# A change to a kernel

A Trainium2 kernel in raw Bass. Each change is traced through the code before it is run; then its result is given, and at the end why.

## The inputs

From the reference program:

~~~python
D_MODEL = 1024
BATCH = 1
SEQ = 512
DEPTH = 2
CHUNK = 64
N_A_LAYERS = DEPTH // 2
N_B_LAYERS = DEPTH - N_A_LAYERS
MLA_HEADS = 8
Q_LORA = 384
KV_LORA = 256
NOPE_DIM = 128
ROPE_DIM = 64
V_DIM = 128
ROPE_THETA = 10000.0
Q_BLOCK = 128
B_HEADS = 16
B_HEAD_DIM = 64
LEFT_CHUNKS = 8
BAND = (LEFT_CHUNKS + 1) * CHUNK
MAX_REL = 256
REL_TABLE = MAX_REL + CHUNK
D_FF = -(-8 * D_MODEL // (3 * 256)) * 256
EPS = 1e-6
DEPTH_2 = 1
N_HEADS = 8
HEAD_DIM = 64
N_KV_GROUPS = 2
HEADS_PER_GROUP = N_HEADS // N_KV_GROUPS
ATTN_WIDTH = N_HEADS * HEAD_DIM
KV_WIDTH = N_KV_GROUPS * HEAD_DIM
CMP_BLOCK = 32
CMP_STRIDE = 16
CMP_HIDDEN = 128
SEL_BLOCK = 64
SEL_TOP = 16
WINDOW = 512
Q_CHUNK = 64
FORCE_BONUS = 1.0e4
NEG_INF = -1.0e30
CONV_CH = 512
CONV_WIDTH = 31
FFN_DIM = 2816
FFN_CONV_WIDTH = 3
NORM_EPS = 1e-6
IN_SIZES = (ATTN_WIDTH, KV_WIDTH, KV_WIDTH, KV_WIDTH, KV_WIDTH, KV_WIDTH, KV_WIDTH,
            3 * N_HEADS, 2 * CONV_CH, 2 * D_MODEL)
N_IN = sum(IN_SIZES)
def setup_inputs(seed=0):
    out = dict(first_inputs(seed))
    for name, value in second_inputs(seed + 1).items():
        if name != "x":
            out[name + "_2"] = value
    return out
def setup_inputs(seed=0):
    import zlib
    import numpy as np
    out = dict(_drawn_inputs(seed))
    spreads = {}
    factors = {'norm1_g_2': 4.783,
     'cmp_pe_k_2': 8.0,
     'cmp_pe_v_2': 7.585,
     'cmp_k_w1_2': 5.377,
     'cmp_k_w2_2': 5.47,
     'conv_dw_b_2': 8.0,
     'conv_ln_g_2': 5.845,
     'conv_ln_b_2': 22.098,
     'norm2_g_2': 2.827,
     'ffn_dw_b_2': 7.447}
    for name, (base, spread) in spreads.items():
        noise = np.random.default_rng([zlib.crc32(name.encode()), seed]).standard_normal(out[name].shape)
        drawn = base * np.exp(spread * noise) if base else spread * noise
        out[name] = __import__('jax').numpy.asarray(drawn.astype(out[name].dtype))
    for name, factor in factors.items():
        out[name] = (out[name] * factor).astype(out[name].dtype)
    return out
~~~

## The kernel

This version passes the check below. Parts that the changes do not touch are left out, as marked.

~~~python
import numpy as np
import concourse.bass as bass
from concourse import mybir
from concourse.alu_op_type import AluOpType as ALU
F32 = mybir.dt.float32
F32R = mybir.dt.float32r
I32 = mybir.dt.int32
ACT = mybir.ActivationFunctionType
AX = mybir.AxisListType
P = 128
T = 512
D = 1024
KD = D // P
FF = 2816
KF = FF // P
QL, KVL = 384, 256
HEADS_A, NOPE, ROPE = 8, 128, 64
PAIRS_B = 8
PAIRS_C = 4
QT = T // P
# ... lines 21 to 27 left out
HUGE = 3.0e38
# ... lines 29 to 31 left out
    at = 0
# ... lines 33 to 44 left out
        for half in range(2):
# ... lines 46 to 93 left out
        for half in range(2):
# ... lines 95 to 109 left out
    at, where = 0, {}
# ... lines 111 to 122 left out
def shape_constants():
    c = np.zeros((P, N_CONST), np.float32)
    def put(name, a):
        at, n = CONST_AT[name]
# ... lines 127 to 140 left out
    half = ROPE // 2
# ... lines 142 to 145 left out
class Signal:
    def __init__(self, nc, name, unit=1):
        self.sem, self.unit, self.value, self.after, self.known = nc.alloc_semaphore(name), unit, 0, {}, False
    def done(self, *keys):
        self.value += self.unit
        for key in keys:
            self.after[key] = self.value
        return self.sem, self.unit
    def at(self, key):
        return self.sem, self.after[key] if self.known else 1
# ... lines 156 to 158 left out
    def wait_ge(self, sem, value):
        return self
    def then_inc(self, sem, value):
        return self
# ... lines 163 to 166 left out
def build(nc, x_in, pos_in, stream, gains_in, consts_in, rel_in, w1_in, out):
    n_units = weight_units(None)[0]
    KB = 1024
    def sb(name, shape, offset, dt=F32):
        return nc.alloc_sbuf_tensor_at(name, shape, dt, offset=offset)
    X = 16512
    HH, HL = X + 16 * KB, X + 32 * KB
    WR = X + 48 * KB
    Y = WR + 24 * KB
    R = Y + 16 * KB
    C = R + 88 * KB
    x = sb("x", [P, KD, T], X)
    hh = sb("hh", [P, KD, T], HH, F32R)
    hl = sb("hl", [P, KD, T], HL, F32R)
    raw = [sb(f"raw{j}", [P, 1024], WR + 4 * KB * j) for j in range(2)]
    whi = [sb(f"whi{j}", [P, 1024], WR + 8 * KB + 4 * KB * j, F32R) for j in range(2)]
    wlo = [sb(f"wlo{j}", [P, 1024], WR + 16 * KB + 4 * KB * j, F32R) for j in range(2)]
# ... lines 184 to 203 left out
    h2h = sb("h2h", [P, KD, T], R2, F32R)
    h2l = sb("h2l", [P, KD, T], R2 + 16 * KB, F32R)
    R3 = R2 + 32 * KB
    qB = [sb(f"qB{b}", [P, T], R3 + 2 * KB * b) for b in range(2)]
    kB = [sb(f"kB{b}", [P, T], R3 + 4 * KB + 2 * KB * b) for b in range(2)]
    vB = [sb(f"vB{b}", [P, QT, P], R3 + 8 * KB + 2 * KB * b) for b in range(2)]
# ... lines 210 to 224 left out
    tmp = [sb(f"tmp{j}", [P, T], C + 2 * KB * j) for j in range(8)]
    rs = [sb(f"rs{j}", [P, T], C + 16 * KB + 2 * KB * ((j + 2) % 3)) for j in range(3)]
    C2 = C + 22 * KB
    n_fixed = CONST_AT["maskA"][0]
    cst = sb("cst", [P, n_fixed], C2)
# ... lines 230 to 233 left out
    stat = sb("stat", [P, 64], C3)
# ... lines 235 to 243 left out
    bank = [nc.alloc_psum_tensor(f"bank{j}", [P, T], F32) for j in range(8)]
    def cc(name, a=0, n=None):
        o, w = CONST_AT[name]
        return cst[:, o + a:o + a + (w if n is None else n)]
    def gg(name, k=0, n=1):
        return gn[:, GAIN_AT[name][0] + k:GAIN_AT[name][0] + k + n]
    ident, ones = cc("ident"), cc("ones")
# ... lines 251 to 257 left out
    out_put = Signal(nc, "out_stored", 16)
    w_hi, w_lo = Signal(nc, "weight_high"), Signal(nc, "weight_low")
    proj, summed = Signal(nc, "projected"), Signal(nc, "summed")
    scored, turned, mixed = Signal(nc, "scored"), Signal(nc, "transposed"), Signal(nc, "mixed")
    high, squared, expd = Signal(nc, "high_part"), Signal(nc, "squared"), Signal(nc, "exponent")
    spread, made = Signal(nc, "transposed_copied"), Signal(nc, "function_applied")
    evicted, low, stats = Signal(nc, "evicted"), Signal(nc, "low_part"), Signal(nc, "statistic")
    normed, joined, formed = Signal(nc, "normalised"), Signal(nc, "joined"), Signal(nc, "vector_formed")
    every = raw_in + x_got + bias_got + w1_got + [
# ... lines 267 to 272 stand in the diff
            e.dma_start(raw[u % 2][:, :], stream[u, :, :]).then_inc(*raw_in[u % 2].done(u))
    def round_unit(e):
        u = turn["act"]
        turn["act"] += 1
# ... lines 277 to 289 stand in the diff
        turn["pe"] += 1
# ... lines 291 to 297 stand in the diff
    def project(e, bk, hb, lb, key, ks=KD):
        u = next_unit(e)
        for k in range(ks):
            mm = product(e, u, k, bank[bk][:, :], hb[:, k, :], lb[:, k, :], k == 0, k == ks - 1)
        mm.then_inc(*proj.done(key, ("unit", u)))
    SPOT = {0: (0, 0), 2: (0, 128), 1: (1, 0), 3: (2, 0)}
    ORDER = (0, 2, 1, 3)
    PO = {0: 0, 1: 128, 2: 384, 3: 768}
    GROUPS = ((0, (0, 2)), (1, (1,)), (2, (3,)))
    def W(t):
        return (t + 1) * P
    def pe_scores(e, g, n, pieces):
        b, tiles = GROUPS[g]
        for t in tiles:
            for i, (qf, kf) in enumerate(pieces):
# ... lines 313 to 315 left out
    def dve_min(e, n, t, pb, st, bias, scale):
        b, c = SPOT[t]
        e.tensor_tensor_reduce(out=pb[:, PO[t]:PO[t] + W(t)], in0=bank[b][:, c:c + W(t)], in1=bias[:, T - W(t):T],
                               scale=-scale, scalar=HUGE, op0=ALU.add, op1=ALU.min,
                               accum_out=stat[:, st + t:st + t + 1]).then_inc(*stats.done((n, "min", t)))
# ... lines 321 to 328 left out
    def act_exp(e, n, pb, st):
        for t in ORDER:
            r = pb[:, PO[t]:PO[t] + W(t)]
            e.wait_ge(*stats.at((n, "min", t)))
            e.activation(r, r, ACT.Exp, scale=-1.0, bias=stat[:, st + t:st + t + 1],
                         accum_out=stat[:, st + 4 + t:st + 5 + t]).then_inc(*expd.done((n, t)))
    def dve_normalise(e, n, pb, st, gate=None):
        r = stat[:, st + 8:st + 12]
        e.wait_ge(*expd.at((n, ORDER[-1])))
        e.reciprocal(r, stat[:, st + 4:st + 8]).then_inc(*stats.done((n, "inv")))
        e.wait_ge(*stats.at((n, "inv")))
        if gate is not None:
            e.tensor_tensor(r, r, gate, ALU.mult).then_inc(*stats.done((n, "gated")))
            e.wait_ge(*stats.at((n, "gated")))
# ... lines 343 to 365 left out
    def pe_times_v(e, n, vf, r0, r1, first=True, last=True):
# ... lines 367 to 371 left out
    def pe_token_major(e, n, src, banks=(5, 6)):
# ... lines 373 to 384 left out
    def dve_scale(e, bk, r, dst, key):
        e.tensor_tensor(dst, bank[bk][:, :], r[:, :], ALU.mult).then_inc(*evicted.done(key))
    def act_square(e, dst, src, key):
        e.activation(dst[:, :], src, ACT.Square).then_inc(*squared.done(key))
    def pe_sum(e, bk, src, first, last, key):
        e.matmul(bank[bk][:, :], ones, src, start=first, stop=last).then_inc(*summed.done(key))
    def dve_mean(e, r, bk, n, key):
        e.wait_ge(*summed.at(key))
        e.tensor_scalar(r[:, :], bank[bk][:, :], 1.0 / n, EPS, ALU.mult, ALU.add).then_inc(*stats.done((key, "mean")))
    def act_root(e, r, key):
        e.wait_ge(*stats.at((key, "mean")))
        e.activation(r[:, :], r[:, :], ACT.Sqrt).then_inc(*made.done((key, "root")))
    def dve_inverse(e, r, key):
        e.wait_ge(*made.at((key, "root")))
        e.reciprocal(r[:, :], r[:, :]).then_inc(*stats.done((key, "inv")))
    def dve_low(e, lo, src, gain, hi, key):
        e.wait_ge(*high.at(key))
        e.scalar_tensor_tensor(lo, src, gain, hi.bitcast(F32), ALU.mult, ALU.subtract).then_inc(*low.done(key))
# ... lines 403 to 416 left out
            op = e.tensor_scalar(ang[:, :], ang[:, :], cc("inv"), None, ALU.mult)
        elif n in (2, 9):
            op = e.tensor_scalar(kk_[:, :], ang[:, :], float(1.0 / TWO_PI), 0.0 if n == 2 else 0.25, ALU.mult, ALU.add)
        elif n in (3, 10):
            op = e.tensor_scalar(kk_[:, :], kk_[:, :], MAGIC, None, ALU.add)
        elif n in (4, 11):
            op = e.tensor_scalar(kk_[:, :], kk_[:, :], -MAGIC, None, ALU.add)
        elif n in (5, 12):
            op = e.scalar_tensor_tensor(rr[:, :], kk_[:, :], -c1, ang[:, :], ALU.mult, ALU.add)
        elif n in (6, 13):
            op = e.scalar_tensor_tensor(rr[:, :], kk_[:, :], -c2, rr[:, :], ALU.mult, ALU.add)
        elif n in (7, 14):
# ... lines 429 to 701 left out
    def mla_dve(e):
# ... lines 703 to 706 left out
        dve_mean(e, rs[2], 7, KVL, ("a", 4))
        dve_inverse(e, rs[2], ("a", 4))
        e.wait_ge(*stats.at((("a", 4), "inv")))
# ... lines 710 to 712 left out
        for p in range(NA):
# ... lines 714 to 716 left out
                mla_unit_dve(e, 0, p + 1)
            mla_probs_dve(e, p, 1)
            dve_normalise(e, ("A", p, 1), probsA[1], 16)
            if more:
                mla_unit_dve(e, 1, p + 1)
            mla_out_dve(e, p, 0)
            if more:
                mla_unit_dve(e, 2, p + 1)
                mla_probs_dve(e, p + 1, 0)
# ... lines 726 to 732 stand in the diff
            e.wait_ge(*formed.at((key, "sq", m - 1)))
        e.tensor_tensor(tmp[7][:, :], tmp[7][:, :], tmp[m % 2][:, :], ALU.add).then_inc(*formed.done((key, "sq", m)))
    def square_tile(e, key, m, src):
        if m >= 3:
# ... lines 737 to 756 stand in the diff
        e.wait_ge(*summed.at((key, "tokens")))
        e.activation(stat[:, 12:16], bank[7][:, 0:QT], ACT.Sqrt, scale=1.0 / D, bias=cc("eps"))\
            .then_inc(*made.done((key, "root")))
# ... lines 760 to 768 stand in the diff
            if m >= 2:
                e.wait_ge(*evicted.at((key, m - 2)))
            project(e, m % 2, oh, ol, (key, m))
# ... lines 772 to 782 stand in the diff
            e.tensor_copy(y[:, m, :], bank[m % 2][:, :]).then_inc(*evicted.done((key, m)))
# ... lines 784 to 832 stand in the diff
                if (half, kk) == (0, 0):
                    e.wait_ge(*low.at((key, KF - 2)))
                if (half, kk) == (0, KF // 2 - 1):
                    e.wait_ge(*low.at((key, KF - 1)))
                end = kk == KF // 2 - 1
                for r, m in ([(r, m) for m in range(4) for r in range(2)] if end
                             else [(r, m) for r in range(2) for m in (2, 3, 0, 1)]):
                    if kk == 0 and r == 0 and half == 0 and m < 2:
                        e.wait_ge(*evicted.at((key, ("gate", "up")[m], KF - 1)))
                    mm = product(e, u, 4 * r + m, bank[4 * half + m][:, :], fh[:, 2 * kk + r, :], fl[:, 2 * kk + r, :],
                                 kk == 0 and r == 0, end and r == 1)
                    if end and r == 1:
                        mm.then_inc(*(proj.done((key, "down", 4 * half + m), ("unit", u)) if m == 3
                                      else proj.done((key, "down", 4 * half + m))))
                if not end:
                    mm.then_inc(*proj.done(("unit", u)))
        e.wait_ge(*evicted.at((key, "down", 5)))
# ... lines 850 to 859 stand in the diff
                        e.wait_ge(*(low.at((key, j - 1)) if r else formed.at((key, "product", j - 1))))
                    e.activation(tmp[4 + r][:, :], tmp[2 + r][:, :], ACT.Identity, scale=gg("fdw", (r * KF + j) * 3 + 2),
# ... lines 862 to 874 stand in the diff
                    e.wait_ge(*evicted.at((key, "down", mi)))
# ... lines 876 to 881 stand in the diff
            for r, part in enumerate(("gate", "up")):
                e.wait_ge(*proj.at((key, part, j)))
                if j and not conv:
                    e.wait_ge(*(low.at((key, j - 1)) if r else formed.at((key, "product", j - 1))))
                if j and conv:
                    e.wait_ge(*formed.at((key, part, j - 1)))
                dve_scale(e, b0 + r, rs[0], tmp[2 + r][:, :], (key, part, j))
                if conv:
                    u, acc = tmp[2 + r], tmp[4 + r]
                    e.wait_ge(*made.at((key, part, j)))
                    e.scalar_tensor_tensor(acc[:, 1:T], u[:, 0:T - 1], gg("fdw", (r * KF + j) * 3 + 1), acc[:, 1:T],
                                           ALU.mult, ALU.add).then_inc(*formed.done((key, part, j, 1)))
                    e.wait_ge(*formed.at((key, part, j, 1)))
                    e.scalar_tensor_tensor(acc[:, 2:T], u[:, 0:T - 2], gg("fdw", (r * KF + j) * 3), acc[:, 2:T],
                                           ALU.mult, ALU.add).then_inc(*formed.done((key, part, j)))
            g, u = (tmp[4], tmp[5]) if conv else (tmp[2], tmp[3])
            e.wait_ge(*made.at((key, "silu", j)))
            if conv:
                e.wait_ge(*formed.at((key, "up", j)))
            else:
                e.wait_ge(*evicted.at((key, "up", j)))
            e.tensor_tensor(u[:, :], u[:, :], g[:, :], ALU.mult).then_inc(*formed.done((key, "product", j)))
            e.wait_ge(*formed.at((key, "product", j)))
            e.tensor_scalar(fh[:, j, :], u[:, :], 1.0, None, ALU.mult).then_inc(*formed.done((key, "high", j)))
            e.wait_ge(*formed.at((key, "high", j)))
            e.tensor_tensor(fl[:, j, :], u[:, :], fh[:, j, :].bitcast(F32), ALU.subtract).then_inc(*low.done((key, j)))
        for half in range(2):
            for m in range(4):
                mi = 4 * half + m
                e.wait_ge(*proj.at((key, "down", mi)))
                if conv:
                    e.tensor_tensor(x[:, mi, :], bank[mi][:, :], x[:, mi, :], ALU.add).then_inc(*evicted.done((key, "down", mi)))
                else:
                    e.tensor_copy(y[:, mi, :], bank[mi][:, :]).then_inc(*evicted.done((key, "down", mi)))
# ... lines 916 to 920 left out
    PAIR_SPOT = {(0, 0): (0, 0), (0, 2): (0, P), (0, 1): (4, 0), (0, 3): (1, 0),
                 (1, 0): (2, 0), (1, 2): (2, P), (1, 1): (6, 0), (1, 3): (3, 0)}
    TURNED = (((0, 0),), ((1, 0), (3, 384)), ((2, 0),))
    TURNED_IN = ((0, 1, 4), (2, 3, 7))
    PT_AT = {0: 0, 1: 512, 3: 896, 2: 1024}
    def pair_scores_pe(e, n, qf, kf):
        for t in ORDER:
            for h in range(2):
                bk, c = PAIR_SPOT[h, t]
# ... lines 930 to 932 left out
    def pair_mins_dve(e, n, h, pb, bias, scale):
        st = 16 * h
        for t in ORDER:
            bk, c = PAIR_SPOT[h, t]
            e.wait_ge(*scored.at((n, h, bk)))
            e.tensor_tensor_reduce(out=pb[:, PO[t]:PO[t] + W(t)], in0=bank[bk][:, c:c + W(t)], in1=bias[:, T - W(t):T],
                                   scale=-scale, scalar=HUGE, op0=ALU.add, op1=ALU.min,
                                   accum_out=stat[:, st + t:st + t + 1]).then_inc(*stats.done(((n, h), "min", t)))
    def pair_transposes_pe(e, n, probs):
        e.wait_ge(*stats.at(((n, 1), "min", ORDER[-1])))
        for h in range(2):
            for i, parts in enumerate(TURNED):
                for k, c in parts:
                    bk = TURNED_IN[h][i]
# ... lines 947 to 951 left out
    def pair_spread_act(e, n, PTs):
        for h in range(2):
            for i, (at, w) in enumerate(((0, 512), (512, 512), (1024, 256))):
                e.wait_ge(*turned.at((n, h, i)))
                e.activation(PTs[h][:, at:at + w], bank[TURNED_IN[h][i]][:, 0:w], ACT.Copy).then_inc(*spread.done((n, h, i)))
    def pair_times_v_pe(e, n, vf, PTs, first=True, last=True):
# ... lines 958 to 964 left out
    def load_bias(e, p, h):
        if p:
            e.wait_ge(*stats.at(((("B", p - 1), h), "min", 3)))
        elif h == 0:
            e.wait_ge(*bias_put.at(0))
        e.dma_start(biasB[h][:, :], bias_dram[2 * p + h, :, :]).then_inc(*bias_got[h].done(p))
    def b_values_pe(e, p):
        e.wait_ge(*evicted.at(("vB", p)))
        for t in range(QT):
            mm = e.transpose(bank[5][:, t * P:(t + 1) * P], vtmpB[:, t * P:(t + 1) * P], ident)
        mm.then_inc(*turned.done(("vB", p)))
    def b_values_act(e, p):
        e.wait_ge(*turned.at(("vB", p)))
        e.activation(vB[p % 2][:, :, :], bank[5][:, :].rearrange("p (k c) -> p k c", c=P), ACT.Copy).then_inc(*spread.done(("vB", p)))
    def b_mins_dve(e, p, h):
        e.wait_ge(*bias_got[h].at(p))
        corner = biasB[h][0:CHUNK, T - CHUNK:T]
        e.tensor_scalar(corner, corner, 0.0, MASKED, ALU.mult, ALU.add).then_inc(*formed.done(("B", p, h, "mask")))
        e.wait_ge(*formed.at(("B", p, h, "mask")))
        if p:
# ... lines 985 to 1027 stand in the diff
                project(e, 6, hh, hl, ("kB", p + 1))
                b_values_pe(e, p + 1)
            if p:
                e.wait_ge(*low.at(("B", p - 1)))
            pair_transposes_pe(e, ("B", p), probsB)
            if more:
                e.wait_ge(*spread.at(("vB", p + 1)))
                project(e, 5, h2h, h2l, ("qB", p + 1))
            pair_times_v_pe(e, ("B", p), lambda k, h: vB[p % 2][:, k, 64 * h:64 * h + 64], PTB)
    def b_act(e):
        b_first_act(e)
        for p in range(PAIRS_B):
            more = p + 1 < PAIRS_B
            for h in range(2):
                if p:
                    e.wait_ge(*stats.at((((("B", p - 1), h)), "inv")))
                act_exp(e, (("B", p), h), probsB[h], 16 * h)
# ... lines 1045 to 1049 left out
            if p:
                e.wait_ge(*mixed.at(("B", p - 1)))
# ... lines 1052 to 1055 left out
    def b_dve(e):
        b_first_dve(e)
        for p in range(PAIRS_B):
            more, nb = p + 1 < PAIRS_B, (p + 1) % 2
            b_mins_dve(e, p, 0)
            b_mins_dve(e, p, 1)
            if more:
                e.wait_ge(*proj.at(("vB", p + 1)))
                if p == 0:
                    e.wait_ge(*turned.at(("vB", 0)))
                dve_scale(e, 5, rs[0], vtmpB[:, :], ("vB", p + 1))
            dve_normalise(e, (("B", p), 0), probsB[0], 0)
            dve_normalise(e, (("B", p), 1), probsB[1], 16)
            if more:
                e.wait_ge(*proj.at(("kB", p + 1)))
                dve_scale(e, 6, rs[0], kB[nb][:, :], ("kB", p + 1))
                e.wait_ge(*proj.at(("qB", p + 1)))
                dve_scale(e, 5, rs[0], qB[nb][:, :], ("qB", p + 1))
            e.wait_ge(*mixed.at(("B", p)))
            e.tensor_scalar(oh[:, p, :], bank[7][:, :], 1.0, None, ALU.mult).then_inc(*formed.done(("B", p, "high")))
# ... lines 1076 to 1090 stand in the diff
        e.wait_ge(*evicted.at("g"))
        for t in range(QT):
            mm = e.transpose(bank[5][:, t * P:(t + 1) * P], tmp[7][:, t * P:(t + 1) * P], ident)
        mm.then_inc(*turned.done("g"))
        for s in range(2):
            e.wait_ge(*evicted.at((("za", "zg")[s], 3)))
            project(e, s, hh, hl, ("cmp", s))
        e.wait_ge(*formed.at(("conv", 3)))
        for c in range(4):
            pe_sum(e, 7, zc[:, c, :], c == 0, c == 3, ("zc", c))
        compress_pe(e, 0)
        for c in range(4):
            e.wait_ge(*squared.at(("zc", c)))
            pe_sum(e, 7, tmp[c % 2][:, :], c == 0, c == 3, ("zc2", c))
        compress_pe(e, 1)
        for br in range(2):
            e.wait_ge(*evicted.at(("kd", 0, 1) if br else ("cmp", 0)))
            project(e, 0, hh, hl, ("kd", br))
            e.wait_ge(*evicted.at(("vC", 0) if br else ("cmp", 1)))
            project(e, 1, hh, hl, ("vC", br))
            pe_token_major(e, ("vC", br), tmp[6])
        project(e, 3, hh, hl, ("qC", 0))
        e.wait_ge(*made.at(("hid", 1)))
# ... lines 1114 to 1116 left out
        for g in range(2):
            for h in range(2):
                mm = e.matmul(bank[2][32 * h:32 * h + N_CMP, 64 * g:64 * g + 64],
                              hid[1][:, g * N_CMP:(g + 1) * N_CMP], gg("w2v", 0, 64), start=True, stop=True)
        mm.then_inc(*mixed.done("vc"))
    def compress_pe(e, s):
        name = ("pek", "pev")[s]
        e.wait_ge(*made.at(("kp", s, 3)))
        e.wait_ge(*w1_got[s].at(0))
        if s:
            e.wait_ge(*made.at(("hid", 0)))
# ... lines 1128 to 1130 left out
        for n in range(16):
            mm = e.matmul(bank[2][:, 64:65], w1[s][:, n, :], gg(name, n), start=n == 0, stop=n == 15)
        mm.then_inc(*mixed.done(("cmp", s)))
    def compress_act(e, s):
        e.wait_ge(*evicted.at(("pe", s)))
        e.activation(hid[s][:, 0:2 * N_CMP], bank[2][:, 0:2 * N_CMP], ACT.Gelu_apprx_tanh, bias=stat[:, 60 + s:61 + s])\
            .then_inc(*made.done(("hid", s)))
    def compress_dve(e, s):
        e.wait_ge(*mixed.at(("cmp", s)))
# ... lines 1140 to 1151 stand in the diff
                round_unit(e)
                gate_act(e, 3 * c + j)
        e.wait_ge(*turned.at("g"))
        e.activation(gtok[:, :, :], bank[5][:, :].rearrange("p (k c) -> p k c", c=P)[:, :, 0:24], ACT.Sigmoid)\
            .then_inc(*made.done("gtok"))
        for s in range(2):
            round_unit(e)
            e.wait_ge(*evicted.at(("cmp", s)))
            if s == 0:
                e.wait_ge(*formed.at(("conv", 3)))
            for g in range(2):
                r = slice(64 * g, 64 * g + 64)
                e.activation(kp[s][0:64, g, :], tmp[5 + s][r, :], ACT.Copy).then_inc(*made.done(("kp", s, 2 * g)))
                e.activation(kp[s][64:128, g, 0:T - 1], tmp[5 + s][r, 1:T], ACT.Copy).then_inc(*made.done(("kp", s, 2 * g + 1)))
        compress_act(e, 0)
        for c in range(4):
            e.wait_ge(*formed.at(("centred", c)))
            if c >= 2:
                e.wait_ge(*summed.at(("zc2", c - 2)))
            act_square(e, tmp[c % 2], zc[:, c, :], ("zc", c))
# ... lines 1172 to 1175 left out
        for c in range(4):
            tb = 2 + c % 2
            e.wait_ge(*formed.at(("unit", c)))
            if c >= 2:
                e.wait_ge(*low.at(("z", c - 2)))
            e.activation(tmp[tb][:, :], zc[:, c, :], ACT.Silu, scale=gg("lng", c), bias=gg("lnb", c))\
                .then_inc(*made.done(("z", c)))
            e.wait_ge(*made.at(("z", c)))
            e.activation(oh[:, 4 + c, :], tmp[tb][:, :], ACT.Copy).then_inc(*high.done(("z", c)))
        round_unit(e)
    def branch_act(e, br):
        round_unit(e)
        e.wait_ge(*evicted.at(("kd", br, 0)))
        e.activation(kd[br][0][64:128, :], kd[br][0][0:64, :], ACT.Copy).then_inc(*made.done(("kd", br, 0)))
        e.wait_ge(*evicted.at(("kd", br, 1)))
        e.activation(kd[br][1][0:64, :], kd[br][1][64:128, :], ACT.Copy).then_inc(*made.done(("kd", br, 1)))
# ... lines 1192 to 1206 left out
        e.tensor_tensor(gsig[:, i, :], bank[bk][:, :], rs[0][:, :], ALU.mult).then_inc(*evicted.done(("gate", i)))
# ... lines 1208 to 1253 left out
            e.tensor_tensor(zc[:, c, :], zc[:, c, :], rs[2][:, :], ALU.mult).then_inc(*formed.done(("unit", c)))
# ... lines 1255 to 1302 left out
    def c_normalise_dve(e, n):
# ... lines 1304 to 1306 left out
        gate = gtok[:, :, 3 * h + 1 + br:3 * h + 2 + br].rearrange("p t a -> p (t a)")
# ... lines 1308 to 1322 left out
    def compressed_front_dve(e, p):
# ... lines 1324 to 1345 left out
        gate = gtok[:, :, 6 * p:6 * p + 6].rearrange("p t (e b) -> p t e b", b=3)[:, :, :, 0]
# ... lines 1347 to 1414 left out
    def c_act(e):
        c_first_act(e)
        for n in range(-2, NC_):
            p = n // 4
            if n >= 1:
                e.wait_ge(*mixed.at(("C", n - 1)))
# ... lines 1421 to 1432 left out
            elif n % 4 == 3:
                round_unit(e)
                gate_act(e, 12 + p)
                e.wait_ge(*mixed.at(("C", n)))
                e.activation(oh[:, p, :], bank[7][:, :], ACT.Copy).then_inc(*high.done(("C", p)))
    def c_dve(e):
        c_first_dve(e)
        for n in range(-2, NC_):
# ... lines 1441 to 1447 left out
            elif n + 1 < NC_:
                c_normalise_dve(e, n + 1)
            if n < 0:
                continue
            if n % 4 == 1 and p + 1 < PAIRS_C:
                e.wait_ge(*proj.at(("qC", p + 1)))
                if p:
                    e.wait_ge(*scored.at((("C", 4 * p - 1), 2)))
                dve_scale(e, 3 + (p + 1) % 2, rs[0], qC[(p + 1) % 2][:, :], ("qC", p + 1))
            elif n % 4 == 3:
# ... lines 1458 to 1463 stand in the diff
            u = next_unit(e)
            if m == 0:
                e.wait_ge(*low.at(("C", 3)))
            if m >= 2:
                e.wait_ge(*evicted.at(("conv_br", m - 2)))
            for k in range(4):
                mm = product(e, u, 4 + k, bank[bb][:, :], oh[:, 4 + k, :], ol[:, 4 + k, :], k == 0, k == 3)
            mm.then_inc(*proj.done(("conv_br", m)))
            for k in range(4):
                mm = product(e, u, k, bank[ba][:, :], oh[:, k, :], ol[:, k, :], k == 0, k == 3)
            mm.then_inc(*proj.done(("attn_br", m), ("unit", u)))
        for m in range(KD):
            u = next_unit(e)
# ... lines 1477 to 1509 stand in the diff
            e.wait_ge(*proj.at(("attn_br", m)))
            if m == 0:
                e.wait_ge(*made.at(("gate", 15)))
            e.tensor_tensor(tmp[ta][:, :], bank[ba][:, :], gsig[:, m, :], ALU.mult).then_inc(*evicted.done(("attn_br", m)))
            e.tensor_tensor(tmp[tb][:, :], bank[bb][:, :], gsig[:, 8 + m, :], ALU.mult).then_inc(*evicted.done(("conv_br", m)))
# ... lines 1515 to 1532 stand in the diff
        for k in range(KD):
            e.scalar_tensor_tensor(y[:, k, :], x[:, k, :], gg("final", k), bank[7][:, :], ALU.mult, ALU.mult)\
                .then_inc(*joined.done(("out", k)))
    def final_act(e):
        for k in range(KD):
            e.wait_ge(*joined.at(("out", k)))
            e.dma_start(out_v[:, k, :], y[:, k, :]).then_inc(*out_put.done(k))
        e.wait_ge(*out_put.at(KD - 1))
    def sync_program(e):
        x_v = x_in.rearrange("(k p) t -> p k t", p=P)
        e.dma_start(x[:, 0:4, :], x_v[:, 0:4, :]).then_inc(*x_got[0].done(0))
        e.dma_start(raw[0][:, :], stream[0, :, :]).then_inc(*raw_in[0].done(0))
        e.dma_start(x[:, 4:8, :], x_v[:, 4:8, :]).then_inc(*x_got[1].done(0))
        e.dma_start(raw[1][:, :], stream[1, :, :]).then_inc(*raw_in[1].done(1))
        load_units(e)
    def gpsimd_program(e):
        low_units(e)
    def tensor_program(e):
# ... lines 1551 to 1561 stand in the diff
        ffn_pe(e, "F2", True)
    def scalar_program(e):
        latents_act(e)
        mla_act(e)
        out_act(e, "oA")
        join_act(e, "j0", "fpre0")
        ffn_act(e, "F0", False)
        b_act(e)
        out_act(e, "oB")
        join_act(e, "j2", "fpre1")
        ffn_act(e, "F1", False)
        c_act(e)
        merge_act(e)
        ffn_act(e, "F2", True)
# ... lines 1576 to 1602 left out
    with block:
        @block.sync
        def _(e):
            sync_program(e)
        @block.gpsimd
        def _(e):
            gpsimd_program(e)
        @block.tensor
        def _(e):
            tensor_program(e)
        @block.scalar
        def _(e):
            scalar_program(e)
        @block.vector
        def _(e):
            vector_program(e)
def kernel(**inputs):
# ... lines 1620 to 1654 left out
    args = [nc.dram_tensor(n, v.shape, mybir.dt.from_np(v.dtype), kind="ExternalInput").ap() for n, v in arrays.items()]
    args.append(nc.dram_tensor("out", (D, T), F32, kind="ExternalOutput").ap())
# ... lines 1657 to 1659 left out
~~~

## The check

Each version is built for the chip and then run in the instruction-level simulator with its race detector on. The run must end, and the outputs must be finite and agree with the reference within bounds. A version can fail by a data race, a semaphore race, a deadlock, NaN or inf, wrong values, a read of memory that it has not written, or a refusal by the build. The simulator fills memory that was never written with NaN and refuses most reads of bytes that still belong to an earlier tile. The race detector takes semaphore waits and drains, with what follows from them, as order. Queue order serves between TensorE's matmuls and transposes, except in the row-tile case below; on another engine it does not order a compute instruction's write after an earlier compute instruction's read, whatever the distance. It also counts as data races, when nothing orders them, two engines on one PSUM bank and 32-partition quadrant, reads included; two matmuls from different row tiles of one tiling mode into one bank and quadrant; and two Pool instructions in which different Q7 cores both read or both write the same 16 partitions, the cores being counted from each operand's start partition. A wait on an engine's compute instruction covers its earlier compute instructions. Most reads of SBUF or PSUM bytes last written under another tensor's name are refused, padding included.

## Change 1, to the kernel above

~~~diff
--- before.py
+++ after.py
@@ -267,6 +267,29 @@
         gains_got, consts_got, pos_got, mask_got, rel_got, rel_put, bias_put, out_put, w_hi, w_lo, proj, summed, scored,
         turned, mixed, high, squared, expd, spread, made, evicted, low, stats, normed, joined, formed]
     turn = {}
+    FIRST = {"F0": 26, "B": 92, "F1": 124, "C": 190, "F2": 241}
+    OWN_AT = {"F0": R + 72 * KB, "B": R, "F1": R + 48 * KB, "C": R, "F2": R + 48 * KB}
+    slot, before = [], []
+    last_in = [None, None]
+    for u in range(n_units):
+        own = [n for n in FIRST if u - FIRST[n] in (0, 1)]
+        if own:
+            at = OWN_AT[own[0]] + 8 * KB * (u - FIRST[own[0]])
+            slot.append((sb(f"own_hi{u}", [P, 1024], at, F32R), sb(f"own_lo{u}", [P, 1024], at + 4 * KB, F32R)))
+            before.append(None)
+        else:
+            j = 0 if last_in[0] is None or (last_in[1] is not None and last_in[0] < last_in[1]) else 1
+            slot.append((whi[j], wlo[j]))
+            before.append(last_in[j])
+            last_in[j] = u
+    def own_slot_free(e, u):
+        if u - FIRST["B"] in (0, 1) or u - FIRST["C"] in (0, 1):
+            b = FIRST["B"] if u < FIRST["C"] else FIRST["C"]
+            e.wait_ge(*proj.at(("unit", b - 11 + 1 + 2 * (u - b))))
+        elif u == FIRST["F1"]:
+            e.wait_ge(*proj.at(("qB", PAIRS_B - 1)))
+        elif u == FIRST["F2"]:
+            e.wait_ge(*evicted.at(("conv_br", KD - 1)))
     def load_units(e):
         for u in range(2, n_units):
             e.wait_ge(*w_lo.at(u - 2))
@@ -277,13 +300,14 @@
         if u >= n_units:
             return
         e.wait_ge(*raw_in[u % 2].at(u))
-        if u >= 2:
-            e.wait_ge(*proj.at(("unit", u - 2)))
-        e.activation(whi[u % 2][:, :], raw[u % 2][:, :], ACT.Copy).then_inc(*w_hi.done(u))
+        if before[u] is not None:
+            e.wait_ge(*proj.at(("unit", before[u])))
+        own_slot_free(e, u)
+        e.activation(slot[u][0][:, :], raw[u % 2][:, :], ACT.Copy).then_inc(*w_hi.done(u))
     def low_units(e):
         for u in range(n_units):
             e.wait_ge(*w_hi.at(u))
-            e.tensor_tensor(wlo[u % 2][:, :], raw[u % 2][:, :], whi[u % 2][:, :].bitcast(F32), ALU.subtract)\
+            e.tensor_tensor(slot[u][1][:, :], raw[u % 2][:, :], slot[u][0][:, :].bitcast(F32), ALU.subtract)\
                 .then_inc(*w_lo.done(u))
     def next_unit(e):
         u = turn["pe"]
@@ -291,7 +315,7 @@
         e.wait_ge(*w_lo.at(u))
         return u
     def product(e, u, blk, o, h, l, first, last):
-        wh, wl = (w[u % 2][:, blk * P:(blk + 1) * P] for w in (whi, wlo))
+        wh, wl = (w[:, blk * P:(blk + 1) * P] for w in slot[u])
         e.matmul(o, wh, h, start=first, stop=False)
         e.matmul(o, wh, l, start=False, stop=False)
         return e.matmul(o, wl, h, start=False, stop=last)
@@ -726,7 +750,18 @@
             mla_out_dve(e, p, 1)
     def fill_clock(e, n):
         for _ in range(n):
-            e.matmul(bank[5][:, :], ones, cst[:, 0:T], start=True, stop=True)
+            e.matmul(bank[5][:, 0:P], ones, ident, start=True, stop=True)
+    def token_sums_pe(e, bk, src, first, last):
+        for t in range(QT):
+            mm = e.matmul(bank[bk][:, t:t + 1], src[:, t * P:(t + 1) * P], ones[:, 0:1], start=first and t == 0,
+                          stop=last and t == QT - 1, skip_group_check=True)
+        return mm
+    def spread_tokens_pe(e, bk, key, col):
+        e.wait_ge(*stats.at((key, "tokens")))
+        for t in range(QT):
+            mm = e.matmul(bank[bk][:, t * P:(t + 1) * P], stat[:, col + t:col + t + 1].to_broadcast([P, P]), ident,
+                          start=True, stop=True)
+        mm.then_inc(*summed.done((key, "inverse")))
     def add_square(e, key, m):
         e.wait_ge(*squared.at((key, m)))
         if m > 1:
@@ -737,20 +772,14 @@
             e.wait_ge(*formed.at((key, "sq", m - 2)))
         act_square(e, tmp[m % 2] if m else tmp[7], src, (key, m))
     def token_root_pe(e, key):
+        e.wait_ge(*formed.at((key, "sq", KD - 2)))
+        token_sums_pe(e, 7, tmp[7], True, False)
         fill_clock(e, 2)
-        e.wait_ge(*formed.at((key, "sq", KD - 2)))
-        for t in range(QT):
-            e.matmul(bank[7][:, t:t + 1], tmp[7][:, t * P:(t + 1) * P], ones[:, 0:1], start=t == 0, stop=False,
-                     skip_group_check=True)
         e.wait_ge(*squared.at((key, KD - 1)))
-        for t in range(QT):
-            mm = e.matmul(bank[7][:, t:t + 1], tmp[(KD - 1) % 2][:, t * P:(t + 1) * P], ones[:, 0:1], start=False,
-                          stop=t == QT - 1, skip_group_check=True)
-        mm.then_inc(*summed.done((key, "tokens")))
-        fill_clock(e, 2)
-        e.wait_ge(*formed.at((key, "diagonal")))
-        e.matmul(bank[7][:, :], ones, tmp[7][:, :], start=True, stop=True).then_inc(*summed.done((key, "inverse")))
-        fill_clock(e, 2)
+        token_sums_pe(e, 7, tmp[(KD - 1) % 2], False, True).then_inc(*summed.done((key, "tokens")))
+        fill_clock(e, 3)
+        spread_tokens_pe(e, 7, key, 12)
+        fill_clock(e, 12)
     def token_root_act(e, key, src):
         e.activation(stat[:, 28:29], cc("eps"), ACT.Sqrt).then_inc(*made.done((key, "table")))
         square_tile(e, key, KD - 1, src)
@@ -760,9 +789,6 @@
     def token_root_dve(e, key):
         e.wait_ge(*made.at((key, "root")))
         e.reciprocal(stat[:, 12:16], stat[:, 12:16]).then_inc(*stats.done((key, "tokens")))
-        e.wait_ge(*stats.at((key, "tokens")))
-        e.tensor_tensor(tmp[7][:, :].rearrange("p (t c) -> p t c", t=QT), ident.unsqueeze(1).to_broadcast([P, QT, P]),
-                        stat[:, 12:16].unsqueeze(2).to_broadcast([P, QT, P]), ALU.mult).then_inc(*formed.done((key, "diagonal")))
     def out_pe(e, key):
         e.wait_ge(*low.at(("A", NA - 1, 1) if key == "oA" else ("B", PAIRS_B - 1)))
         for m in range(KD):
@@ -772,11 +798,16 @@
         token_root_pe(e, key)
     def out_act(e, key):
         for m in range(KD):
-            round_unit(e)
-            e.wait_ge(*evicted.at((key, m)))
+            if m == KD - 2:
+                round_unit(e)
+                round_unit(e)
             if m < KD - 1:
+                round_unit(e)
+                e.wait_ge(*evicted.at((key, m)))
                 square_tile(e, key, m, y[:, m, :])
+        e.wait_ge(*evicted.at((key, KD - 1)))
         token_root_act(e, key, y[:, KD - 1, :])
+        round_unit(e)
     def out_dve(e, key):
         for m in range(KD):
             e.wait_ge(*proj.at((key, m)))
@@ -784,49 +815,65 @@
             if m >= 2:
                 add_square(e, key, m - 1)
         token_root_dve(e, key)
-    def join_pe(e, key, bk, out_key):
-        u = next_unit(e)
+    def join_pe(e, key, outs):
+        us = [next_unit(e) for _ in outs]
         for k in range(KD):
-            e.wait_ge(*low.at((key, k)))
-            mm = product(e, u, k, bank[bk][:, :], hh[:, k, :], hl[:, k, :], k == 0, k == KD - 1)
-            if k == KD - 1:
-                mm.then_inc(*proj.done(out_key, ("unit", u)))
+            for i, (u, (bk, out_key, second)) in enumerate(zip(us, outs)):
+                e.wait_ge(*low.at((key, "second", k) if second else (key, k)))
+                h, l = (h2h, h2l) if second else (hh, hl)
+                mm = product(e, u, k, bank[bk][:, :], h[:, k, :], l[:, k, :], k == 0, k == KD - 1)
+                if k == KD - 1:
+                    mm.then_inc(*proj.done(out_key, ("unit", u)))
             e.wait_ge(*squared.at((key, k)))
-            pe_sum(e, 6, tmp[k % 2][:, :], k == 0, k == KD - 1, (key, k))
-    def join_act(e, key, gain):
+            token_sums_pe(e, 6, tmp[k % 2], k == 0, k == KD - 1).then_inc(*summed.done((key, k)))
+    def join_root_pe(e, key):
+        spread_tokens_pe(e, 6, key, 16)
+    def join_act(e, key, gain, second=None):
         for k in range(KD):
             e.wait_ge(*joined.at((key, k)))
             e.activation(hh[:, k, :], x[:, k, :], ACT.Copy, scale=gg(gain, k)).then_inc(*high.done((key, k)))
             if k >= 2:
                 e.wait_ge(*summed.at((key, k - 2)))
             act_square(e, tmp[k % 2], x[:, k, :], (key, k))
-        act_root(e, rs[0], (key, KD - 1))
+            if second:
+                e.activation(h2h[:, k, :], x[:, k, :], ACT.Copy, scale=gg(second, k)).then_inc(*high.done((key, "second", k)))
+        e.wait_ge(*summed.at((key, KD - 1)))
+        e.activation(stat[:, 16:20], bank[6][:, 0:QT], ACT.Sqrt, scale=1.0 / D, bias=cc("eps"))\
+            .then_inc(*made.done((key, "root")))
+        e.wait_ge(*summed.at((key, "inverse")))
+        e.activation(rs[0][:, :], bank[6][:, :], ACT.Copy).then_inc(*made.done((key, "inv")))
     def join_tile(e, key, post, k):
         tb = 2 + k % 4
         e.tensor_tensor(tmp[tb][:, :], y[:, k, :], bank[7][:, :], ALU.mult).then_inc(*formed.done((key, "scaled", k)))
         e.wait_ge(*formed.at((key, "scaled", k)))
         e.scalar_tensor_tensor(x[:, k, :], tmp[tb][:, :], gg(post, k), x[:, k, :], ALU.mult, ALU.add)\
             .then_inc(*joined.done((key, k)))
-    def join_dve(e, key, before, post, gain):
+    def join_dve(e, key, before, post, gain, second=None):
         e.wait_ge(*summed.at((before, "inverse")))
         join_tile(e, key, post, 0)
         for k in range(KD):
             if k + 1 < KD:
                 join_tile(e, key, post, k + 1)
             dve_low(e, hl[:, k, :], x[:, k, :], gg(gain, k), hh[:, k, :], (key, k))
-        dve_mean(e, rs[0], 6, D, (key, KD - 1))
-        dve_inverse(e, rs[0], (key, KD - 1))
-        e.wait_ge(*stats.at(((key, KD - 1), "inv")))
+            if second:
+                dve_low(e, h2l[:, k, :], x[:, k, :], gg(second, k), h2h[:, k, :], (key, "second", k))
+        join_root_dve(e, key)
+    def join_root_dve(e, key):
+        e.wait_ge(*made.at((key, "root")))
+        e.reciprocal(stat[:, 16:20], stat[:, 16:20]).then_inc(*stats.done((key, "tokens")))
+        e.wait_ge(*made.at((key, "inv")))
     def ffn_pe(e, key, conv):
         for j in range(KF):
             b0 = 2 if j == 0 else 0
+            if j == 0:
+                continue
             if j >= 2:
                 e.wait_ge(*evicted.at((key, "gate", j - 1)))
-            if j:
                 project(e, b0, hh, hl, (key, "gate", j))
-            if j >= 2:
                 e.wait_ge(*evicted.at((key, "up", j - 1)))
             project(e, b0 + 1, hh, hl, (key, "up", j))
+            if j == 1:
+                join_root_pe(e, {"F0": "j0", "F1": "j2", "F2": "x2"}[key])
         for half in range(2):
             for kk in range(KF // 2):
                 u = next_unit(e)
@@ -850,10 +897,11 @@
         token_root_pe(e, (key, "down"))
     def ffn_act(e, key, conv):
         for j in range(KF):
-            round_unit(e)
+            if j:
+                round_unit(e)
             if conv:
                 for r, part in enumerate(("gate", "up")):
-                    if r:
+                    if r and j:
                         round_unit(e)
                     e.wait_ge(*evicted.at((key, part, j)))
                     if j:
@@ -862,13 +910,17 @@
                                  bias=gg("fdwb", r * KF + j)).then_inc(*made.done((key, part, j)))
                 e.wait_ge(*formed.at((key, "gate", j)))
             else:
-                round_unit(e)
+                if j:
+                    round_unit(e)
                 e.wait_ge(*evicted.at((key, "gate", j)))
             g = tmp[4 if conv else 2]
             e.activation(g[:, :], g[:, :], ACT.Silu).then_inc(*made.done((key, "silu", j)))
         for half in range(2):
-            for kk in range(KF // 2):
+            for kk in range(KF // 2 - half):
                 round_unit(e)
+                if half and kk == 8:
+                    round_unit(e)
+                    round_unit(e)
             for m in range(4):
                 mi = 4 * half + m
                 if mi < KD - 1:
@@ -876,6 +928,7 @@
                     square_tile(e, (key, "down"), mi, (x if conv else y)[:, mi, :])
         e.wait_ge(*evicted.at((key, "down", KD - 1)))
         token_root_act(e, (key, "down"), (x if conv else y)[:, KD - 1, :])
+        round_unit(e)
     def ffn_dve(e, key, conv):
         for j in range(KF):
             b0 = 2 if j == 0 else 0
@@ -985,43 +1038,29 @@
             e.wait_ge(*turned.at((("B", p - 1), h, 2)))
         pair_mins_dve(e, ("B", p), h, probsB[h], biasB[h], SCALE_B)
     def b_first_pe(e):
-        join_pe(e, "j1", 5, ("vB", 0))
-        project(e, 0, hh, hl, ("kB", 0))
-        u = next_unit(e)
-        for k in range(KD):
-            e.wait_ge(*low.at(("pre1", k)))
-            mm = product(e, u, k, bank[1][:, :], h2h[:, k, :], h2l[:, k, :], k == 0, k == KD - 1)
-        mm.then_inc(*proj.done(("qB", 0), ("unit", u)))
-        b_values_pe(e, 0)
+        join_pe(e, "j1", ((5, ("vB", 0), False), (0, ("kB", 0), False), (1, ("qB", 0), True)))
+        fill_clock(e, 2)
+        join_root_pe(e, "j1")
     def b_first_act(e):
-        join_act(e, "j1", "kvsrc")
-        round_unit(e)
-        e.wait_ge(*stats.at((("j1", KD - 1), "inv")))
+        join_act(e, "j1", "kvsrc", "pre1")
         load_bias(e, 0, 0)
         load_bias(e, 0, 1)
         round_unit(e)
-        for k in range(KD):
-            e.activation(h2h[:, k, :], x[:, k, :], ACT.Copy, scale=gg("pre1", k)).then_inc(*high.done(("pre1", k)))
-        round_unit(e)
         b_values_act(e, 0)
     def b_first_dve(e):
-        join_dve(e, "j1", ("F0", "down"), "fpost0", "kvsrc")
-        e.wait_ge(*proj.at(("vB", 0)))
+        join_dve(e, "j1", ("F0", "down"), "fpost0", "kvsrc", "pre1")
+        dve_scale(e, 1, rs[0], qB[0][:, :], ("qB", 0))
+        dve_scale(e, 0, rs[0], kB[0][:, :], ("kB", 0))
         dve_scale(e, 5, rs[0], vtmpB[:, :], ("vB", 0))
-        e.wait_ge(*proj.at(("kB", 0)))
-        dve_scale(e, 0, rs[0], kB[0][:, :], ("kB", 0))
-        for k in range(KD):
-            dve_low(e, h2l[:, k, :], x[:, k, :], gg("pre1", k), h2h[:, k, :], ("pre1", k))
-        e.wait_ge(*proj.at(("qB", 0)))
-        dve_scale(e, 1, rs[0], qB[0][:, :], ("qB", 0))
     def b_pe(e):
         b_first_pe(e)
         for p in range(PAIRS_B):
             more = p + 1 < PAIRS_B
-            e.wait_ge(*evicted.at(("qB", p)))
+            e.wait_ge(*evicted.at(("qB", p) if p else ("kB", 0)))
             pair_scores_pe(e, ("B", p), qB[p % 2], kB[p % 2])
             if more:
                 if p == 0:
+                    b_values_pe(e, 0)
                     e.wait_ge(*spread.at(("vB", 0)))
                 project(e, 5, hh, hl, ("vB", p + 1))
                 e.wait_ge(*stats.at(((("B", p), 1), "min", 1)))
@@ -1076,15 +1115,16 @@
             e.wait_ge(*formed.at(("B", p, "high")))
             e.tensor_tensor(ol[:, p, :], bank[7][:, :], oh[:, p, :].bitcast(F32), ALU.subtract).then_inc(*low.done(("B", p)))
     def c_first_pe(e):
-        join_pe(e, "j3", 4, "g")
+        join_pe(e, "j3", ((4, "g", False), (0, ("za", 0), False), (1, ("zg", 0), False)))
         for c in range(4):
             if c:
                 e.wait_ge(*evicted.at(("za", c - 1)))
-            project(e, 0, hh, hl, ("za", c))
-            if c:
+                project(e, 0, hh, hl, ("za", c))
                 e.wait_ge(*evicted.at(("zg", c - 1)))
-            project(e, 1, hh, hl, ("zg", c))
+                project(e, 1, hh, hl, ("zg", c))
             for j in range(3):
+                if (c, j) == (0, 1):
+                    join_root_pe(e, "j3")
                 if (c, j) > (0, 1):
                     e.wait_ge(*evicted.at(("gate", 3 * c + j - 2 if j == 2 else 3 * c + j - (1 if j == 0 else 3))))
                 project(e, 2 + j % 2, hh, hl, ("gate", 3 * c + j))
@@ -1140,12 +1180,13 @@
         e.tensor_copy(stat[:, 60 + s:61 + s], bank[2][:, 64:65]).then_inc(*evicted.done(("pe", s)))
     def c_first_act(e):
         join_act(e, "j3", "norm1")
-        round_unit(e)
+        e.wait_ge(*proj.at(("unit", FIRST["C"] + 1)))
         for s in range(2):
             e.dma_start(w1[s][:, :, :], w1_in[s]).then_inc(*w1_got[s].done(0))
         for c in range(4):
             round_unit(e)
-            round_unit(e)
+            if c:
+                round_unit(e)
             e.wait_ge(*evicted.at(("zg", c)))
             e.activation(tmp[3][:, :], tmp[3][:, :], ACT.Sigmoid).then_inc(*made.done(("zg", c)))
             for j in range(3):
@@ -1458,6 +1499,8 @@
                 gate_dve(e, 12 + p, 3)
                 e.wait_ge(*high.at(("C", p)))
                 e.tensor_tensor(ol[:, p, :], bank[7][:, :], oh[:, p, :].bitcast(F32), ALU.subtract).then_inc(*low.done(("C", p)))
+    mh = sb("merged_hi", [P, KD, T], Y, F32R)
+    ml = sb("merged_lo", [P, KD, T], R + 64 * KB, F32R)
     def merge_pe(e):
         for m in range(KD):
             ba, bb = 2 * (m % 2), 2 * (m % 2) + 1
@@ -1477,33 +1520,34 @@
             if m < 2:
                 e.wait_ge(*evicted.at(("conv_br", 6)))
             else:
-                e.wait_ge(*evicted.at(("x", m - 2)))
+                e.wait_ge(*joined.at(("x2", m - 2)))
             for k in range(KD):
                 if m == 0:
                     e.wait_ge(*low.at(("merge", k)))
-                mm = product(e, u, k, bank[m % 2][:, :], hh[:, k, :], hl[:, k, :], k == 0, k == KD - 1)
+                mm = product(e, u, k, bank[m % 2][:, :], mh[:, k, :], ml[:, k, :], k == 0, k == KD - 1)
             mm.then_inc(*proj.done(("x", m), ("unit", u)))
-        e.wait_ge(*formed.at(("x2", "sq", KD - 1)))
-        pe_sum(e, 6, tmp[7][:, :], True, True, "x2")
-        u = next_unit(e)
-        for k in range(KD):
-            e.wait_ge(*low.at(("norm2", k)))
-            mm = product(e, u, k, bank[2][:, :], hh[:, k, :], hl[:, k, :], k == 0, k == KD - 1)
-        mm.then_inc(*proj.done(("F2", "gate", 0), ("unit", u)))
+        join_pe(e, "x2", ((2, ("F2", "gate", 0), False), (3, ("F2", "up", 0), False), (0, ("F2", "gate", 1), False)))
     def merge_act(e):
         for m in range(KD):
             round_unit(e)
             e.wait_ge(*formed.at(("merge", m)))
-            e.activation(hh[:, m, :], tmp[2 + m % 2][:, :], ACT.Copy).then_inc(*high.done(("merge", m)))
+            e.activation(mh[:, m, :], tmp[2 + m % 2][:, :], ACT.Copy).then_inc(*high.done(("merge", m)))
+        e.activation(stat[:, 28:29], cc("eps"), ACT.Sqrt).then_inc(*made.done(("x2", "table")))
         for m in range(KD):
+            if m == KD - 2:
+                round_unit(e)
+                round_unit(e)
             round_unit(e)
-            e.wait_ge(*evicted.at(("x", m)))
-            square_tile(e, "x2", m, x[:, m, :])
-        for k in range(KD):
-            if k == 0:
-                e.wait_ge(*proj.at(("x", KD - 1)))
-            e.activation(hh[:, k, :], x[:, k, :], ACT.Copy, scale=gg("norm2", k)).then_inc(*high.done(("norm2", k)))
-        act_root(e, rs[0], "x2")
+            e.wait_ge(*joined.at(("x2", m)))
+            e.activation(hh[:, m, :], x[:, m, :], ACT.Copy, scale=gg("norm2", m)).then_inc(*high.done(("x2", m)))
+            if m >= 2:
+                e.wait_ge(*summed.at(("x2", m - 2)))
+            act_square(e, tmp[m % 2], x[:, m, :], ("x2", m))
+        e.wait_ge(*summed.at(("x2", KD - 1)))
+        e.activation(stat[:, 16:20], bank[6][:, 0:QT], ACT.Sqrt, scale=1.0 / D, bias=cc("eps"))\
+            .then_inc(*made.done(("x2", "root")))
+        e.wait_ge(*summed.at(("x2", "inverse")))
+        e.activation(rs[0][:, :], bank[6][:, :], ACT.Copy).then_inc(*made.done(("x2", "inv")))
     def merge_dve(e):
         for m in range(KD):
             ba, bb, ta, tb = 2 * (m % 2), 2 * (m % 2) + 1, 2 + m % 2, 4 + m % 2
@@ -1515,18 +1559,12 @@
             e.wait_ge(*evicted.at(("conv_br", m)))
             e.tensor_tensor(tmp[ta][:, :], tmp[ta][:, :], tmp[tb][:, :], ALU.add).then_inc(*formed.done(("merge", m)))
             e.wait_ge(*high.at(("merge", m)))
-            e.tensor_tensor(hl[:, m, :], tmp[ta][:, :], hh[:, m, :].bitcast(F32), ALU.subtract).then_inc(*low.done(("merge", m)))
+            e.tensor_tensor(ml[:, m, :], tmp[ta][:, :], mh[:, m, :].bitcast(F32), ALU.subtract).then_inc(*low.done(("merge", m)))
         for m in range(KD):
             e.wait_ge(*proj.at(("x", m)))
-            e.tensor_tensor(x[:, m, :], bank[m % 2][:, :], x[:, m, :], ALU.add).then_inc(*evicted.done(("x", m)))
-            if m >= 2:
-                add_square(e, "x2", m - 1)
-        add_square(e, "x2", KD - 1)
-        for k in range(KD):
-            dve_low(e, hl[:, k, :], x[:, k, :], gg("norm2", k), hh[:, k, :], ("norm2", k))
-        dve_mean(e, rs[0], 6, D, "x2")
-        dve_inverse(e, rs[0], "x2")
-        e.wait_ge(*stats.at(("x2", "inv")))
+            e.tensor_tensor(x[:, m, :], bank[m % 2][:, :], x[:, m, :], ALU.add).then_inc(*joined.done(("x2", m)))
+            dve_low(e, hl[:, m, :], x[:, m, :], gg("norm2", m), hh[:, m, :], ("x2", m))
+        join_root_dve(e, "x2")
     out_v = out.rearrange("(k p) t -> p k t", p=P)
     def final_dve(e):
         e.wait_ge(*summed.at((("F2", "down"), "inverse")))
@@ -1551,11 +1589,11 @@
         latents_pe(e)
         mla_pe(e)
         out_pe(e, "oA")
-        join_pe(e, "j0", 2, ("F0", "gate", 0))
+        join_pe(e, "j0", ((2, ("F0", "gate", 0), False), (3, ("F0", "up", 0), False), (0, ("F0", "gate", 1), False)))
         ffn_pe(e, "F0", False)
         b_pe(e)
         out_pe(e, "oB")
-        join_pe(e, "j2", 2, ("F1", "gate", 0))
+        join_pe(e, "j2", ((2, ("F1", "gate", 0), False), (3, ("F1", "up", 0), False), (0, ("F1", "gate", 1), False)))
         ffn_pe(e, "F1", False)
         c_pe(e)
         merge_pe(e)
~~~

### Trace

1. Diff in order.
 - Slots: `FIRST`, `OWN_AT`, `slot`, `before` and `own_slot_free` give two units per phase their own 8 KB each. All others alternate over `whi/wlo`.
 - `round_unit`, `low_units`, `product`: indexed by `slot[u]`, and the `u - 2` wait becomes `before[u]`.
 - `fill_clock`: writes `bank[5][:, 0:P]`.
 - `token_sums_pe`, `spread_tokens_pe`: new, on banks 6 and 7 and `stat` columns 12 and 16. The diagonal in `tmp[7]` goes.
 - `out_act`: 10 rounds instead of 8.
 - `join_pe`: several outputs per pass. `join_act`, `join_dve`: token statistics and an optional second gain.
 - `ffn_pe`, `ffn_act`: j = 0 moves into the join, and rounds shift.
 - `b_first_*`: bank 5, 0 and 1 outputs in one join, with `fill_clock(e, 2)` after it.
 - `c_first_*`: the same, with g, za and zg.
 - `merge_*`: `mh` at `Y`, `ml` at `R + 64 * KB`, and the F2 join interleaved with squares and sums on PE.

2. Unit numbering. Do the `FIRST` constants hold? F0 uses 44 gate/up and 22 down units: 26 + 66 = 92. B uses 24 and oB 8: 124. F1 ends at 190. C uses 1 + 8 + 12 + 2 + 4 + 1 = 28, then 3 qC and 4 gates: 35. Merge uses 16, so 190 + 51 = 241. The constants agree, and the merge's x units are 233 to 240.

3. How far ACT runs ahead of PE. The latents lines are left out, so the lead is called a. `out_act` makes 6 rounds for m = 0..5, 3 at m = 6, none at m = 7 and one at the end. With a = 2 these are units 20..25, then 26, 27, 28, and finally 29. This puts the pair at `m == KD - 2` exactly on own units 26 and 27. `ffn_pe` needs unit 29 before `join_root_pe`, and `join_act` waits for that root, so a = 2 closes it. Changes in rounds: out +2 each time, FFN 42 + 24 = 66, `b_first_act` −2, `c_first_act` −2, merge +2.

4. Slots. Units 0..25 alternate. Units 26 and 27 are own, so 28 takes slot 0 with `before` = 24, and 29 takes slot 1 with `before` = 25. `proj.at(("unit", before[u]))` covers the PE reads of both halves, since the increment sits on the unit's last matmul and MATMULs complete in program order. For B, units 92 and 93 wait for units 82 and 84. The layout of `fh` and `fl` is left out, so what those bytes held is not settled here.

5. Token sums. Is accumulation right? `start=first and t == 0` clears bank 6's bits once. Columns 1..3 then overwrite, and k = 1..7 add, as the Trainium skill's PSUM page describes for `first_mm`. ACT reads columns 0..3 after `summed.at((key, KD - 1))`. `spread_tokens_pe` waits on `stats`, which DVE raises after `made` root, so ACT's read precedes PE's rewrite. The product with `ident` gives `stat[n]` in every row, as wanted.

6. F0 join. PE takes units 26, 27, 28, then `low`, `squared` and sums in turn. ACT's `join_act` has no round inside the loop and needs none. `summed.at((key, k - 2))` is met, because PE already holds its three units. The same holds for j2 and j3: with a lead of 2 the third unit is rounded before the join, and unit 193 for `("gate", 0)` before the C root.

7. B join and `fill_clock(e, 2)`. Bank 5 holds `("vB", 0)` from `join_pe`, and DVE reads it only in `dve_scale(e, 5, rs[0], vtmpB...)`, after `join_root_dve`. `e.matmul(bank[5][:, 0:P], ones, ident, start=True, stop=True)` comes between, on the same queue, and overwrites columns 0..127 of the projected values. DVE's read is ordered after it through `summed` inverse and `made` inv. So this is not a race but finite wrong values for tokens 0..127 of pair 0: a fault, visible once outputs are compared.

8. B onwards. The `proj` waits dropped for vB, kB and qB are covered by `made.at((key, "inv"))`, since ACT waited on a later PE instruction. `evicted.at(("kB", 0))` comes after qB's eviction on DVE. `b_values_pe` waits for vB's eviction. ACT's `b_values_act` waits for that transpose, which PE reaches after the scores with no need of ACT's exponent. No cycle appears.

9. Merge, second half. ACT's loop for each m is: `round_unit(e)`; `wait joined(("x2", m))`; write `hh`; `if m >= 2: e.wait_ge(*summed.at(("x2", m - 2)))`; `act_square`. PE's loop runs all eight x projections, each beginning `u = next_unit(e)`, which waits `w_lo`, and only after the loop calls `join_pe(e, "x2", ...)`. The only increment for `("x2", 0)` on `summed` is in that `join_pe`.

10. Run by hand with a = 2. The first ACT loop ends with unit 234 rounded. At m = 0 ACT rounds 235, at m = 1 it rounds 236, and at m = 2 it rounds 237 and then waits `summed` `("x2", 0)`. PE finishes x units 233..237 and asks for 238, x tile 5. `w_lo.at(238)` needs Pool, which needs `w_hi.at(238)`, which is ACT's round at m = 3. ACT stands at m = 2. PE never leaves tile 5, so `join_pe` never starts.

11. Could a larger lead close this? PE must get past 240, and `join_pe` then takes 241, 242 and 243 before its first sum. ACT has rounded 235 + a at its m = 2 wait, so a would have to be 8. The round of plain unit 235 waits for the unit two back, 233. x unit 233 cannot complete before `low.at(("merge", 7))`, which follows ACT's last `high` in the first loop. So after that loop the lead cannot pass 2. The old ACT loop had only `evicted` and `square_tile` waits, served by DVE; the moved sum made PE a party.

12. Ranking. The cycle ACT → PE join → `w_lo` 238 → ACT round 238 exists on every schedule and stops the run before any output is compared. The bank 5 overwrite is certain too, but it raises nothing on its own and would only show in final values. The forecast is a hang in the merge.

Verdict before the run: it deadlocks (chance of passing: 2 in 100).

### Result

The version deadlocked.

~~~text
DeadlockException: Deadlock detected!
simulate(): machine quiescent with 28 timeline(s) still parked — deadlock:
  core 0 I-1267: parked on SemWait { wait: SyncWait { sync_type: semaphore, id: 116, ant_name: Some("weight_high"), wait_mode: sem_ge_imm, wait_value: Some(239), wait_reg: None }, receive_overhead_ns: 35 }
  core 0 I-13335: parked on SemWait { wait: SyncWait { sync_type: semaphore, id: 119, ant_name: Some("summed"), wait_mode: sem_ge_imm, wait_value: Some(66), wait_reg: None }, receive_overhead_ns: 8 }
  core 0 I-16211: parked on SemWait { wait: SyncWait { sync_type: semaphore, id: 123, ant_name: Some("high_part"), wait_mode: sem_ge_imm, wait_value: Some(81), wait_reg: None }, receive_overhead_ns: 7 }
[cut]
~~~

## Trying a fix

Steps 9 and 10: `weight_high` 239 is unit 238, never rounded because ACT awaits `("x2", 0)` sums. Squares must follow all rounds. Step 7's bank 5 fill must go. Additionally, `("F2", "gate", 1)` starts in bank 0 without awaiting tile 6's `joined`.

~~~diff
--- before.py
+++ after.py
@@ -1040,5 +1040,4 @@
     def b_first_pe(e):
         join_pe(e, "j1", ((5, ("vB", 0), False), (0, ("kB", 0), False), (1, ("qB", 0), True)))
-        fill_clock(e, 2)
         join_root_pe(e, "j1")
     def b_first_act(e):
@@ -1527,4 +1526,5 @@
                 mm = product(e, u, k, bank[m % 2][:, :], mh[:, k, :], ml[:, k, :], k == 0, k == KD - 1)
             mm.then_inc(*proj.done(("x", m), ("unit", u)))
+        e.wait_ge(*joined.at(("x2", KD - 2)))
         join_pe(e, "x2", ((2, ("F2", "gate", 0), False), (3, ("F2", "up", 0), False), (0, ("F2", "gate", 1), False)))
     def merge_act(e):
@@ -1541,4 +1541,5 @@
             e.wait_ge(*joined.at(("x2", m)))
             e.activation(hh[:, m, :], x[:, m, :], ACT.Copy, scale=gg("norm2", m)).then_inc(*high.done(("x2", m)))
+        for m in range(KD):
             if m >= 2:
                 e.wait_ge(*summed.at(("x2", m - 2)))
~~~

ACT now rounds units 235 to 244 without needing a sum; 243 and 244 wait only for x units 239 and 240. PE can therefore enter `join_pe`, and the squares then alternate with its sums. `joined` for tile 6 needs no later PE work, so the new wait closes no cycle. Bank 5 keeps the first values. The remaining risk is the placement of `mh` and `ml` over left-out tensors, plus the F2 tail, which the hang hid. Chance of passing: 80 in 100.

The patched version passed the check.

The pass confirms that the patched kernel no longer deadlocks; it was not run on a chip. The patch cures the cycle, giving up the overlap of squares with x projections and one `fill_clock`. No hunk ran alone, so the bank 0 wait is unproven. "Squares must follow all rounds" is too strong: the `summed` waits have to follow the round of 243. "wait only for x units 239 and 240" omits `raw_in`.

## Why change 1 failed

The deciding rule comes from the code: a wait is met only by an increment that can still be issued. Before the change, the loop's squares waited on DVE's `add_square`, and PE summed `tmp[7]` once after it. A chip would hang too; the Trainium skill's page on debugging hangs lists unsatisfiable semaphore waits among the causes. For bank 0, `("F2", "gate", 1)` formerly started after `formed.at(("x2", "sq", KD - 1))`, which follows DVE's last read of the projected x tiles in banks 0 and 1.

The trace in hindsight. The forecast was right, by the true cause. Steps 9 and 10 decided it.

Step 11 is false where it says "The old ACT loop had only `evicted` and `square_tile` waits, served by DVE": `round_unit` also waited on `raw_in` and on `proj`, so PE was already a party. New was a wait on PE work placed after all x tiles.

Step 7's bank 5 overwrite is sound on the code, but the failing run ended before any values were compared; the patched version drops that `fill_clock(e, 2)`. No step noticed the unordered bank 0 overwrite. The lead of step 3 rested on left-out lines; the unit at which the run stopped agrees with it. Step 4 leaves `fh` and `fl` open.

To carry over. When a change makes one engine wait inside a loop for a result another engine issues only after its own loop, check whether that second loop needs later work from the first. When a new output reuses a PSUM bank, find the wait that covers the bank's last reader.
